# A change to a kernel

A Trainium2 kernel in Tile. Each change is traced through the code before it is run; then its result is given, and at the end why.

## The inputs

From the reference program:

~~~python
D_MODEL = 1024
BATCH = 1
SEQ = 1024
DEPTH = 1
CHUNK = 64
HEAD_DIM = 64
MIX_WIDTH = D_MODEL
A_HEADS = (MIX_WIDTH // 2) // HEAD_DIM
A_KV_HEADS = 2
A_GROUP = A_HEADS // A_KV_HEADS
A_WINDOW = 128
A_BAND_CHUNKS = -(-A_WINDOW // CHUNK) + 1
B_HEADS = (MIX_WIDTH - A_HEADS * HEAD_DIM) // HEAD_DIM
B_LEFT_CHUNKS = 8
B_BAND_CHUNKS = B_LEFT_CHUNKS + 1
B_MAX_REL = 128
D_FF = 4 * D_MODEL
EPS = 1e-6
NEG_INF = -1e30
QA_W = A_HEADS * HEAD_DIM
KA_W = A_KV_HEADS * HEAD_DIM
QB_W = B_HEADS * HEAD_DIM
PROJ_W = QA_W + 2 * KA_W + 3 * QB_W
kernel_name = "hybrid_swa_sink_chunk_relpos_block"
_drawn_inputs = setup_inputs
def setup_inputs(seed: int = 0) -> dict:
    key = jax.random.key(seed)
    ks = jax.random.split(key, 13)
    f32 = jnp.float32
    def nrm(k, shape, scale):
        return jax.random.normal(k, shape, f32) * scale
    return {
        "x": nrm(ks[0], (BATCH, SEQ, D_MODEL), 1.0),
        "norm1_g": 1.0 + nrm(ks[1], (DEPTH, D_MODEL), 0.02),
        "w_in": nrm(ks[2], (DEPTH, D_MODEL, PROJ_W), D_MODEL ** -0.5),
        "sinks_a": nrm(ks[3], (DEPTH, A_HEADS), 0.5),
        "rel_bias_b": nrm(ks[4], (DEPTH, B_HEADS, 2 * B_MAX_REL + 1), 0.1),
        "out_norm_a_g": 1.0 + nrm(ks[5], (DEPTH, QA_W), 0.02),
        "out_norm_b_g": 1.0 + nrm(ks[6], (DEPTH, QB_W), 0.02),
        "w_out": nrm(ks[7], (DEPTH, MIX_WIDTH, D_MODEL), MIX_WIDTH ** -0.5),
        "norm2_g": 1.0 + nrm(ks[8], (DEPTH, D_MODEL), 0.02),
        "w_ff1": nrm(ks[9], (DEPTH, D_MODEL, D_FF), D_MODEL ** -0.5),
        "w_ff2": nrm(ks[10], (DEPTH, D_FF, D_MODEL), D_FF ** -0.5),
        "final_norm_g": 1.0 + nrm(ks[11], (D_MODEL,), 0.02),
    }
def setup_inputs(seed=0):
    import zlib
    import numpy as np
    out = dict(_drawn_inputs(seed))
    spreads = {}
    factors = {'out_norm_a_g': 5.267, 'out_norm_b_g': 5.081, 'norm2_g': 3.961, 'final_norm_g': 2.823}
    for name, (base, spread) in spreads.items():
        noise = np.random.default_rng([zlib.crc32(name.encode()), seed]).standard_normal(out[name].shape)
        drawn = base * np.exp(spread * noise) if base else spread * noise
        out[name] = __import__('jax').numpy.asarray(drawn.astype(out[name].dtype))
    for name, factor in factors.items():
        out[name] = (out[name] * factor).astype(out[name].dtype)
    return out
~~~

## The kernel

This version passes the check below. Parts that the changes do not touch are left out, as marked.

~~~python
from contextlib import ExitStack
import concourse.bass as bass
import concourse.tile as tile
from concourse import mybir
from concourse._compat import with_exitstack
from concourse.masks import make_identity
F32 = mybir.dt.float32
F32R = mybir.dt.float32r
I32 = mybir.dt.int32
F16 = mybir.dt.float16
AF = mybir.ActivationFunctionType
ALU = mybir.AluOpType
PSUM = bass.MemoryType.PSUM
DRAM = bass.MemoryType.DRAM
P = 128
SEQ = 1024
D = 1024
NK = D // P
TB = SEQ // P
HALF = 512
DFF = 4096
NQ = DFF // (4 * P)
HD = 64
EPS = 1e-6
NEG = -1e30
# ... lines 26 to 29 left out
TST = 3
LOW_COLS = 256
GQ = 2
# ... lines 33 to 42 left out
ROWS_FROM = 0.3
POOL_NORM = ((1, 0), (1, 1))
EARLY = 7
P_UP = 14
# ... lines 47 to 54 stand in the diff
def kernel_body(
    ctx: ExitStack,
    tc: tile.TileContext,
    x: bass.AP,
# ... lines 59 to 68 left out
    w_out: bass.AP,
# ... lines 70 to 74 left out
):
    nc = tc.nc
    cp = ctx.enter_context(tc.tile_pool(name="cp", bufs=1))
    main = ctx.enter_context(tc.tile_pool(name="main", bufs=1))
    cv = ctx.enter_context(tc.tile_pool(name="cv", bufs=1))
    small = ctx.enter_context(tc.tile_pool(name="small", bufs=4))
# ... lines 81 to 83 left out
    def page(shape, name, dt=F32R):
        return main.tile(shape, dt, tag="pg", bufs=NPAGES, name=name)
    def stage(shape, name, dt=F32):
        return main.tile(shape, dt, tag="ws", bufs=3, name=name)
# ... lines 88 to 99 left out
    ogc = cv.tile([P, 8], F32, name="ogc")
# ... lines 101 to 104 left out
    def load(dst, src, mark=False):
        ins = nc.sync.dma_start(dst, src)
        if last_load[0] is not None:
            dep = mybir.DependencyInfo(mybir.DependencyClass.NoSync, mybir.DependencyReason.DATA)
            tc.add_manual_dep(ins.ins, last_load[0], dep, reason="program order")
        if mark:
            last_load[0] = ins.ins.name
    pe_order = {"on": False, "last": None}
    def pe(ins):
        if pe_order["on"]:
            if pe_order["last"] is not None:
# ... lines 116 to 118 left out
    class InOrder:
        def __init__(self, engine):
            self.engine, self.last = engine, None
        def __getattr__(self, op):
            def issue(*args, **kw):
                ins = getattr(self.engine, op)(*args, **kw)
                if self.last is not None:
# ... lines 126 to 130 left out
    def after(ins, mark=None, key=None):
        if mark:
            turned[mark] = ins.ins.name
        elif key in turned:
            dep = mybir.DependencyInfo(mybir.DependencyClass.NoSync, mybir.DependencyReason.DATA)
            tc.add_manual_dep(ins.ins, turned.pop(key), dep, reason="program order")
# ... lines 137 to 140 left out
    def split_l(engine, lo, full, hi):
        return engine.tensor_tensor(lo, full, f(hi), ALU.subtract)
    def rstd(ss, n, width, name, r=None, then=None, scale=None, eps=None):
        if r is None:
# ... lines 145 to 148 left out
        scale = 1.0 / (4 * n) if scale is None else scale
        nc.scalar.activation(u, ss, AF.Sqrt, bias=eps4 if eps is None else eps, scale=scale)
        if then is not None:
            nc.scalar.activation(warm, u[:, :1], then, scale=0.0)
        nc.vector.tensor_scalar(w, ss, scale, EPS / 4 if eps is None else eps, ALU.mult, ALU.add)
# ... lines 154 to 166 left out
    def in_turn(key, ins):
        if key is not None:
            if key in last_act:
                dep = mybir.DependencyInfo(mybir.DependencyClass.NoSync, mybir.DependencyReason.DATA)
                tc.add_manual_dep(ins.ins, last_act[key], dep, reason="program order")
            last_act[key] = ins.ins.name
    def load_weight(src, shape, name, low_engine, cuts=1, pieces=1):
        st = stage(shape, f"st_{name}")
        w = [page(shape, f"w{hl}_{name}") for hl in range(2)]
        key = "o" if name[0] == "o" else None
        def steps():
            n = shape[1] // cuts
            for i in range(0, shape[1], n):
                load(st[:, i : i + n], src[:, i : i + n])
                for j in range(i, i + n, n // pieces):
                    c = slice(j, j + n // pieces)
                    in_turn(key, nc.scalar.activation(w[0][:, c], st[:, c], AF.Copy))
                    width = shape[2] if len(shape) > 2 else 1
                    short = min(n // pieces, LOW_COLS // width) if low_engine is nc.gpsimd else n // pieces
                    for k in range(j, j + n // pieces, short):
                        c = slice(k, k + short)
                        split_l(low_engine, w[1][:, c], st[:, c], w[0][:, c])
                yield
        if cuts > 1:
            return w, steps()
        for _ in steps():
            pass
        return w
# ... lines 195 to 200 stand in the diff
    def bits_of(top, name, least=-90):
        nc.vector.tensor_scalar(top, top, 2.0**least, None, ALU.max)
        e = small.tile([P, 1], F32, tag="e", bufs=2, name=f"e_{name}")
        nc.vector.tensor_scalar(e.bitcast(I32), top.bitcast(I32), 0xFF << 23, None, ALU.bitwise_and)
# ... lines 205 to 208 left out
    def root_of_bits(e):
        i = e.bitcast(I32)
        nc.vector.tensor_scalar(i, i, float(1 << 23), 0.5, ALU.add, ALU.mult)
        nc.vector.tensor_scalar(i, i, 0xFF << 23, None, ALU.bitwise_and)
        nc.vector.tensor_scalar(i, i, 1.0, float(63 << 23), ALU.mult, ALU.add)
# ... lines 214 to 222 stand in the diff
        nc.vector.tensor_reduce(top, spread, mybir.AxisListType.X, ALU.max)
        return bits_of(top, name, least)
    ap_ = ExitStack()
    sp_ = ExitStack()
    sp = sp_.enter_context(tc.tile_pool(name="sp", bufs=1))
# ... lines 228 to 233 left out
    topA = cv.tile([P, 2], F32, name="topA")
# ... lines 235 to 237 left out
    gains = cv.tile([P, 8], F32, name="gains_o")
    owdn = cv.tile([P, 2], F32, name="owdn")
    g1c = cv.tile([P, 8], F32, name="g1c")
    R1 = page([P, SEQ], "R1", F32)
    nT = [[[page([P, 2, HALF], f"nT{t}{hl}{g}") for g in range(4)] for hl in range(2)] for t in range(2)]
    xs = {}
    def split_xT(t, k, src, gain, act=nc.scalar, dve=nc.vector):
        hi, lo = (nT[t][hl][k // 2][:, k % 2] for hl in range(2))
        act.activation(hi, src, AF.Copy, scale=gain)
        dve.scalar_tensor_tensor(lo, src, gain, f(hi), ALU.mult, ALU.subtract)
# ... lines 248 to 253 left out
    def load_start():
        ws = {kind: [page([P, NK, P], f"w{hl}_{name}") for hl in range(2)] for kind, _, name, _ in first_three}
        act, dve = InOrder(nc.scalar), InOrder(nc.vector)
        def split_w(kind, p, src, high, wait=False):
            hi, lo = (w[:, 2 * p : 2 * p + 2] for w in ws[kind])
            src = src.rearrange("p (a b) -> p a b", a=2)
            if high is dve:
                high.tensor_copy(hi, src)
            else:
                high.activation(hi, src, AF.Copy)
# ... lines 264 to 270 left out
        w0 = sp.tile([P, D], F32, tag="xr", bufs=4, name="w0")
# ... lines 272 to 291 left out
    def token_scales(t):
        ss = small.tile([P, 4], F32, tag="ss4", name=f"ss1_{t}")
        for b in range(4):
            tb = 4 * t + b
            xr = sp.tile([P, D], F32, tag="xr", bufs=4, name=f"xr{tb}")
            load(xr, x[tb * P : (tb + 1) * P, :], True)
            nc.scalar.activation(xr, xr, AF.Square, accum_out=ss[:, b : b + 1])
        rstd(ss, D, 4, f"n1_{t}", r1[:, 4 * t : 4 * t + 4], AF.Exp if t else None)
    def scales_along(t):
# ... lines 301 to 303 left out
        nc.scalar.activation(R1[:, t * HALF : (t + 1) * HALF], tp, AF.Copy)
# ... lines 305 to 308 left out
    def place(acc, kind, name, dst, t, low_engine, st=None, rest=None):
# ... lines 310 to 313 left out
        if st is not None:
            pass
        elif name == "vA":
            st = page([P, 2, HALF], f"ts_{name}_{t}")
        else:
            st = main.tile([P, 2, HALF], F32R, tag="tst", bufs=TST, name=f"ts_{name}_{t}")
        c = slice(t * HALF, (t + 1) * HALF)
        if kind == "v":
            nc.vector.tensor_tensor(f(st[:, 0]), acc, R1[:, c], ALU.mult)
            nc.vector.tensor_reduce(
                topA[:, t : t + 1], f(st[:, 0]), mybir.AxisListType.X, ALU.max, apply_absolute_value=True
            )
            return lambda *where: turn_v(st, name, dst, t, *where)
        if kind[0] == "q":
            nc.vector.scalar_tensor_tensor(f(st[:, 1]), acc, HD**-0.5, R1[:, c], ALU.mult, ALU.mult)
        else:
            nc.vector.tensor_tensor(f(st[:, 1]), acc, R1[:, c], ALU.mult)
        nc.scalar.activation(st[:, 0], f(st[:, 1]), AF.Copy)
        split_l(low_engine, st[:, 1], f(st[:, 1]), st[:, 0])
        def copies(heads):
            for hl in range(2):
                for s in heads:
                    src = f(st[s * HD : (s + 1) * HD, hl])
                    if kind == "q":
                        last = nc.sync.dma_start(f(dst[s][hl * HD : (hl + 1) * HD, c]), src)
                    else:
                        for rep in range(2):
                            last = nc.sync.dma_start(f(dst[2 * hl + s][rep * HD : (rep + 1) * HD, c]), src)
            return last.ins.name
        if rest is None:
            return copies(range(2))
        rest.append(lambda: copies((1,)))
        return copies((0,))
    def turn_v(st, name, dst, t, psum, tag, bufs):
        tp = psum.tile([P, 4, 2, HD], F32, tag=tag, bufs=bufs, name=f"vt_{name}_{t}")
        for b in range(4):
            transpose(tp[:, b].rearrange("p a c -> p (a c)"), f(st[:, 0, b * P : (b + 1) * P]), ident)
# ... lines 351 to 354 left out
    def keys_b(acc, kind, name, dst, t, low_engine):
# ... lines 356 to 365 left out
        split = name == "qB3"
# ... lines 367 to 379 left out
    def values_b(acc, name, dst, t):
# ... lines 381 to 385 left out
        st = halves[name]
# ... lines 387 to 389 left out
        st = st.rearrange("p a b -> p (a b)")
        top, e, up, down = (small.tile([P, 1], F32, tag=f"v{i}", bufs=2, name=f"{i}_{name}") for i in ("top", "e", "up", "down"))
        nc.vector.tensor_reduce(top, st, mybir.AxisListType.X, ALU.max, apply_absolute_value=True)
# ... lines 393 to 418 left out
    def in_proj(c0, kind, name, dst, new, w=None, ts=range(2)):
# ... lines 420 to 422 left out
        for t in ts:
            acc = aps.tile([P, HALF], F32, tag="w", bufs=2, name=f"ip_{name}_{t}")
            for k in range(NK):
                project(acc, w, t, (k,))
                if k == NK - 1:
                    if t == 0 and new is not None:
# ... lines 429 to 440 left out
    KA, VA, Q = new_k("A"), new_v("A"), new_q("A0")
# ... lines 442 to 447 left out
    fb = page([P, 3, 2 * P], "b_A0", F32)
    load(fb[:, 2], dist)
# ... lines 450 to 452 left out
    load(psink, sinks.partition_broadcast(P))
    load(ogc, og)
    def first_acc(n, t):
        return sps.tile([P, HALF], F32, tag=f"ip{n}{t}", bufs=1, name=f"ip_{first_three[n][2]}_{t}")
    def first_place(n, t, acc):
        kind, _, name, dst = first_three[n]
        st = None
        if kind != "v":
            st = page([P, 2, HALF], f"ts_{name}_{t}") if t else sp.tile([P, 2, HALF], F32R, tag="xs", bufs=7, name=f"ts_{name}_{t}")
        return place(acc, kind, name, dst, t, nc.vector, st, rest if kind == "k" else None)
# ... lines 463 to 476 left out
    rest.pop()()
# ... lines 478 to 489 left out
    rest.pop()()
# ... lines 491 to 493 left out
    aps = ap_.enter_context(tc.tile_pool(name="aps", bufs=1, space=PSUM, reuse_waits="tile"))
    group_ps = [ExitStack()]
    group_ps.append(group_ps[0].enter_context(tc.tile_pool(name="psA", bufs=1, space=PSUM, reuse_waits="tile")))
    def banks_of_b():
        if group_ps[0] is not ap_:
            group_ps[0].close()
            group_ps[:] = [ap_, ap_.enter_context(tc.tile_pool(name="psB", bufs=1, space=PSUM, reuse_waits="tile"))]
        return group_ps[1]
    at = ap_.enter_context(tc.tile_pool(name="at", bufs=1, reuse_waits="tile"))
# ... lines 503 to 505 left out
    def pool_of_b():
        if not only_b:
            only_a.close()
            only_b.append(ap_.enter_context(tc.tile_pool(name="atB", bufs=1, reuse_waits="tile")))
        return only_b[0]
    bias_b = [at.tile([P, 5 * P], F32, name=f"b_B{s}") for s in range(2)]
# ... lines 512 to 516 left out
        return pool.tile([P, k * P], F32, tag="P", bufs=3, name=name)
    def window(kind, i):
        nb = min(i, 1 if kind == "A" else 4) + 1
# ... lines 520 to 533 left out
    def exponentials(kind, i, bias, init, S, pr, nm, sm):
        k0, n = window(kind, i)
        w = (2 if kind == "A" else 5) * P
# ... lines 537 to 543 left out
        nc.scalar.activation(pr, pr, AF.Exp, bias=nm, scale=-1.0, accum_out=sm)
        return k0, n, pr
    def stats(name):
        return [small.tile([P, 4], F32, tag=t, name=f"{t}_{name}") for t in ("nm", "sm", "rc")]
    def split_transposed(tp, T, lo, hi):
        after(nc.scalar.activation(T[:, 0, lo:hi], tp, AF.Copy), None, "ACT")
# ... lines 550 to 556 stand in the diff
            self.m = j if kind == "A" else 4 + j
            self.bias, self.out = [], {}
        def biases(self):
            if self.kind == "A" and self.j == 0:
                return first_bias
            if self.bias:
                return self.bias
# ... lines 564 to 570 stand in the diff
                nc.sync.dma_start(b, dist)
                nc.gpsimd.tensor_scalar(b, b, 2.0 ** -(h + 1), None, ALU.mult)
                self.bias.append(b)
            return self.bias
# ... lines 575 to 583 stand in the diff
            return self.out[t]
        def finish(self, t):
            by_act = self.kind == "B" and self.m < 7
            if not by_act:
                self.squares(t, by_act)
            Y = self.out[t]
            if self.y is None:
                y = page([P, 2, HALF], f"y{t}_{self.m}", F16)
            else:
                if t == 0:
                    self.y.append(page([P, 2, 2, HALF], f"y_{self.m}", F16))
                y = self.y[0][:, t]
            nc.scalar.activation(y[:, 0], Y, AF.Copy)
# ... lines 597 to 603 stand in the diff
            Y = self.out[t]
            c = slice(t * HALF, (t + 1) * HALF)
            if self.j == 0 and t == 0:
                sq[self.kind] = page([P, SEQ], f"sq{self.kind}", F32)
            acc = sq[self.kind][:, c]
            down = self.V[1] if self.kind == "B" else None
            if self.j == 0 and by_act:
                nc.scalar.activation(acc, Y, AF.Square, scale=down)
            elif self.j == 0:
                nc.gpsimd.tensor_tensor(acc, Y, Y, ALU.mult)
            elif self.m == 7 and t == 1:
                y2 = page([P, HALF], f"y2{t}_{self.m}", F32)
                nc.scalar.activation(y2, Y, AF.Square, scale=down)
                nc.vector.tensor_tensor(acc, acc, y2, ALU.add)
            else:
                y2 = page([P, HALF], f"y2{t}_{self.m}", F32)
                if self.kind == "B":
                    nc.scalar.activation(y2, Y, AF.Square, scale=down)
# ... lines 622 to 624 left out
    class UnitA:
        def __init__(self, pair, i0):
            self.pair, self.i0, self.name = pair, i0, f"A{pair.j}_{i0}"
# ... lines 628 to 632 left out
        def score(self, s):
# ... lines 634 to 639 left out
            for b in range(2):
                scores("A", self.i0 + b, p.Q[s], p.K[j // 2 :: 2], S[:, b : b + 1])
            for b in range(2):
                c = slice(2 * s + b, 2 * s + b + 1)
                self.P[b, s] = exponentials(
                    "A", self.i0 + b, p.biases()[s], nsink[:, h : h + 1],
# ... lines 646 to 650 left out
            for s in range(2):
                c = slice(2 * s, 2 * s + 2)
# ... lines 653 to 658 left out
        def turn(self, u):
            if group_ps[0] is ap_:
                tp = aps.tile([P, HALF], F32, tag="w", bufs=2, name=f"pt_{self.name}_{u}")
# ... lines 662 to 672 left out
        def apply(self, u):
            p = self.pair
            if u == 0:
                self.av = aps.tile([P, 2, 2, P], F32, tag="av", bufs=2, name=f"av_{self.name}")
# ... lines 677 to 690 left out
            c = slice(self.i0 % 4 * P, (self.i0 % 4 + 2) * P)
            v = lambda a: a.rearrange("p (a b) -> p a b", a=2)
            for s in range(2):
                y = v(ym[s * HD : (s + 1) * HD, c])
                nc.scalar.activation(y, self.av[HD:, :, s, :], AF.Copy, scale=upA[HD:])
                nc.vector.scalar_tensor_tensor(y, self.av[:HD, :, s, :], upA[:HD], y, ALU.mult, ALU.add)
            if self.i0 % 4 == 2:
                p.finish(self.i0 // 4)
    defer, pairs_b, ends = [], [], []
    class UnitB:
# ... lines 701 to 707 left out
        def score(self, b):
            p, h = self.pair, self.h
            if b == 0:
                self.nm, self.sm, self.rc = stats(self.name)
                banks_of_b()
                pool, cols = (pool_of_b(), 40) if self.t else (at, 20)
                self.G = pool.tile([P, cols, P], F16, tag=f"T16_{self.t}", bufs=2, name=f"G_{self.name}")
            c = slice(b, b + 1)
            S = group_ps[1].tile([P, 2, 512], F32, tag="S", bufs=2, name=f"S_{self.name}_{b}")
            pt = at.tile([P, 5 * P], F32, tag="P", bufs=3, name=f"P_{self.name}_{b}")
            scores("B", self.i0 + b, p.Q[self.s], p.K[self.s :: 2], S)
            if defer:
                defer.pop(0)[1]()
# ... lines 721 to 740 stand in the diff
            self.at[self.i0 + b] = (at - k0, n // P)
            at = (at - PLACES[self.t][b - b % 2 if self.t or b > 1 else 1]) * P
            return H[:, at : at + n], H[:, at + n : at + 2 * n], q, self.rc[:, b : b + 1]
        def upper(self, b0, H):
            c = slice(b0, b0 + 2)
            nc.vector.tensor_scalar(self.sm[:, c], self.sm[:, c], 2.0**-P_UP, None, ALU.mult)
            nc.vector.reciprocal(self.rc[:, c], self.sm[:, c])
            for b in (b0, b0 + 1):
                hi, _, q, rc = self.pieces(b, H)
                nc.scalar.activation(hi, q, AF.Copy, scale=rc)
        def lower(self, b0, H):
            for b in (b0, b0 + 1):
                hi, lo, q, rc = self.pieces(b, H)
                nc.vector.scalar_tensor_tensor(lo, q, rc, hi, ALU.mult, ALU.subtract)
            o = PLACES[self.t][b0 if self.t or b0 else 1]
# ... lines 756 to 761 stand in the diff
        def apply(self, kb):
            p = self.pair
            first, last = kb == self.kbs[0], kb == self.kbs[-1]
            if first:
                while any(q[0] is self for q in defer):
                    defer.pop(0)[1]()
                self.av = aps.tile([P, HALF], F32, tag="av", bufs=2, name=f"av_{self.name}")
# ... lines 769 to 782 left out
            ends.append(self.end)
        def end(self):
            p = self.pair
            y = p.rows(self.t)[self.s * HD : (self.s + 1) * HD]
            nc.scalar.activation(y, self.av[HD:], AF.Copy, scale=2.0**-Y_DOWN)
            nc.vector.scalar_tensor_tensor(y, self.av[:HD], 2.0**-Y_DOWN, y, ALU.mult, ALU.add)
# ... lines 789 to 816 stand in the diff
            matmul(ps[:, tb : tb + 1], sq[kind][:, tb * P : (tb + 1) * P], ones, start=True, stop=True)
        if kind == "B":
            return rstd(ps, HALF, TB, f"g{kind}", r)
        v, r, q = (small.tile([P, TB], F32, tag=f"{t}gA", bufs=1, name=f"{t}gA") for t in "vrq")
# ... lines 821 to 825 left out
            nc.gpsimd.tensor_scalar(q, q, -0.5, 1.5, ALU.mult, ALU.add)
            nc.gpsimd.tensor_tensor(r, r, q, ALU.mult)
        nc.vector.tensor_scalar(r, r, dnA, owdn[:, :1], ALU.mult, ALU.mult)
        return r
# ... lines 830 to 846 stand in the diff
        y = ys[q][:, tb // 4, :, tb % 4 * P : (tb % 4 + 1) * P]
        mm3(ps, (y[:, 0], y[:, 1]), [v[:, c] for v in ws[q]], q == 0, q == 3)
    class Filler:
# ... lines 850 to 852 left out
        def add(self, name, work, started=False):
            self.queue.append([name, work, started])
        def ready(self, n):
            for item in self.queue[:n]:
                if not item[2] and (item[0] != "out" or item is self.queue[0]):
# ... lines 858 to 864 left out
        def step(self):
            while self.queue:
# ... lines 867 to 870 left out
                except StopIteration:
                    self.queue.pop(0)
        def steps(self, n):
            self.due += n
            while self.due >= 1:
                self.due -= 1
                self.step()
        def finish(self, name):
            while any(q[0] == name for q in self.queue):
                self.step()
    def interleave(unit, nexts, n_fill, fill_first):
        rows = len(unit.second)
        at_row = NEXT_AT.get((rows, len(nexts)), [n * rows // len(nexts) for n in range(len(nexts))])
        done = 0
        for r, work in enumerate(unit.second):
            work()
            if fill_first:
                fill.steps(n_fill / rows)
            while done < len(nexts) and at_row[done] <= r:
# ... lines 890 to 893 left out
    def interleave_b(unit, nexts, n_fill):
        rows = len(unit.second)
# ... lines 896 to 899 left out
        for k, (at, kind, n) in enumerate(sorted(events)):
            fill.steps(n_fill * (at - spent))
            spent = at
            (unit.second if kind else nexts)[n]()
            if ends and (k == 0 or unit is units[-1][0] and k == len(events) - 1):
                ends.pop()()
        fill.steps(n_fill * (1 - spent))
        while defer and not todo:
            defer.pop(0)[1]()
    def out_proj_a():
        ys, ws = [], []
        for m in range(4):
            ws.append(out_weight(m))
# ... lines 913 to 918 stand in the diff
            for n in range(8):
                q, dh = (n // 2, n % 2) if tb == 0 else (n % 4, n // 4)
                c = slice(dh * HALF, (dh + 1) * HALF)
                if q == 0:
                    ps[dh] = aps.tile([P, HALF], F32, tag="w", bufs=2, name=f"op_A_{tb}_{dh}")
                out_proj_step(ps[dh], ys, ws, q, tb, c)
# ... lines 925 to 927 left out
                if q == 3:
                    o = main.tile([P, HALF], F32, tag="tst", bufs=TST, name=f"o{tb}_{dh}")
                    nc.scalar.activation(o, ps[dh], AF.Copy, scale=rA[:, tb : tb + 1])
# ... lines 931 to 934 left out
    units, y67 = [], [[], []]
    fill.add("A1", ahead_A1, True)
    for j in range(4):
        if j > 1:
            fill.add(f"A{j}", in_proj(QA0 + j * P, "q", f"qA{j}", Qs[j], new_q))
        pair = Pair("A", j, Qs[j], KA, VA)
        units += [(UnitA(pair, i0), f"A{j}", A_FILL) for i0 in range(0, TB, 2)]
    for j in range(4):
# ... lines 943 to 951 left out
        pairs_b.append(pair)
        units += [(UnitB(pair, s, t), f"B{j}", B_FILL[4 * j + 2 * t + s]) for t in range(2) for s in range(2)]
    fill.add("out", out_proj_a())
    ahead = []
    def look_ahead(n):
        while len(ahead) < n and todo:
            unit, name, _ = todo.pop(0)
            fill.finish(name)
            ahead.append(unit)
            yield from unit.first
    todo = list(units)
    ys, ws = [], []
    for n, piece in enumerate(look_ahead(LOOK_AHEAD)):
        piece()
        fill.steps(START_FILL)
        if n == 1:
# ... lines 968 to 987 stand in the diff
            interleave(unit, nexts, n_fill, ahead and ahead[-1].name[0] == "B")
        else:
            interleave_b(unit, nexts, n_fill)
    fill.finish("out")
    rB = small.tile([P, TB], F32, tag="rB", bufs=1, name="rB")
    ys[2:] = [y67[0][0], y67[1][0]]
# ... lines 994 to 1004 left out
    def page16(shape, name, alloc=None):
        return (alloc or page)(shape, name, F16)
    class Top:
        def __init__(self, name, slot, n):
            self.name, self.slot, self.n, self.count = name, slot, n, 0
            self.cols = small.tile([P, 8], F32, tag="tops", bufs=4, name=f"tops_{name}")
        def column(self):
            self.count += 1
            return self.cols[:, self.count - 1 : self.count]
# ... lines 1014 to 1018 left out
        def gather(self):
            assert self.count == self.n
            self.top = small.tile([P, 1], F32, tag="top", bufs=3, name=f"top_{self.name}")
            nc.vector.tensor_reduce(self.top, self.cols[:, : self.n], mybir.AxisListType.X, ALU.max)
        def spread(self):
            self.all = mps.tile([P, P], F32, tag="tp", bufs=2, name=f"all_{self.name}")
            transpose(self.all, self.top.to_broadcast([P, P]), ident)
        def write(self):
            queue[0].dma_start(tops[self.slot].rearrange("a p -> p a"), self.top)
# ... lines 1028 to 1030 left out
        def bits(self, least=-90):
            top = small.tile([P, 1], F32, tag="topall", bufs=3, name=f"topall_{self.name}")
            nc.vector.tensor_reduce(top, self.all, mybir.AxisListType.X, ALU.max)
            return bits_of(top, self.name, least)
        def bits_of_root(self, least):
            return root_of_bits(self.bits(2 * least))
    def pair_psum(name):
        return mps.tile([P, 2, HALF], F32, tag="ab", bufs=3, name=name)
    g2b = mp.tile([P, D], F32, tag="gb", name="g2b")
    nc.sync.dma_start(g2b, norm2_g.partition_broadcast(P))
    xdown, xscale, xeps = (scale_tile(t, "", 1) for t in ("xdown", "xscale", "xeps"))
    def scale_of_x():
        top = small.tile([P, 1], F32, tag="top", bufs=3, name="top_x")
        nc.vector.tensor_reduce(top, g2b, mybir.AxisListType.X, ALU.max, apply_absolute_value=True)
        e = bits_of(top, "x", -40)
# ... lines 1046 to 1048 left out
        nc.vector.tensor_scalar(xscale, xscale, 1.0 / (4 * D), None, ALU.mult)
    opb = {}
    def out_proj_b(tb, qs):
        if 0 in qs:
            opb[tb] = pair_psum(f"op_B_{tb}")
        for q in qs:
            for dh in range(2):
                out_proj_step(opb[tb][:, dh], ys, ws, q, tb, slice(dh * HALF, (dh + 1) * HALF))
            turn()
    rows = {}
    def residual(tb):
        h = hres[tb]
        ps = flat(opb.pop(tb))
# ... lines 1062 to 1064 left out
        return rstd(ss, D, 1, f"n2_{tb}", scale=xscale, eps=xeps)
    def rows2(tb, r=None):
        if r is None:
            r = residual(tb)
        h = hres.pop(tb)
# ... lines 1070 to 1072 left out
        else:
            rows[tb] = page([P, 2, HALF], f"n2_{tb}", F32)
# ... lines 1075 to 1077 left out
    def turn():
        if turns:
            for work in turns.pop(0):
                work()
    def part(n):
        return slice(n * 2 * P, (n + 1) * 2 * P)
# ... lines 1084 to 1090 left out
    def operand(p, n, g, src, engine):
# ... lines 1092 to 1094 left out
        nc.scalar.activation(hi, src, AF.Copy)
        engine.tensor_tensor(lo, src, hi, ALU.subtract)
    def first_half(d, n, g):
# ... lines 1098 to 1100 left out
        nc.scalar.activation(full, turned(0, d, n, g), AF.Copy)
        operand(1 + d, n, g, full, pool)
    def second_half(n, g):
        if g not in S:
            F[2, g] = page([P, 2, HALF], f"F2{g}", F32)
            S[g] = [(page if g else page2)([P, 2, HALF], f"S{i}_{g}", F32) for i in range(4)]
        a11, _, a22 = (F[d, g][:, :, part(n)] for d in range(3))
        nc.scalar.activation(a22, turned(1, 1, n, g), AF.Copy)
# ... lines 1109 to 1111 left out
        dve.tensor_tensor(s3, a11, a21, ALU.subtract)
# ... lines 1113 to 1122 left out
        turns.append([lambda f=f, a=a: f(*a) for f, *a in works])
# ... lines 1124 to 1178 left out
    def split(full, name, engine, alloc, up=None):
        w = alloc(name)
        w = [w[:, hl] for hl in range(2)]
        if up is not None and engine is pool:
            nc.scalar.activation(full, full, AF.Copy, scale=up)
            up = None
        nc.scalar.activation(w[0], full, AF.Copy, scale=1.0 if up is None else up)
        if up is None:
            engine.tensor_tensor(w[1], full, w[0], ALU.subtract)
        else:
            engine.scalar_tensor_tensor(w[1], full, up, w[0], ALU.mult, ALU.subtract)
        return w
# ... lines 1191 to 1205 left out
    def product1(n, p):
# ... lines 1207 to 1216 left out
        for u in range(2):
            cols = slice(u * P, (u + 1) * P)
# ... lines 1219 to 1237 left out
        top = topf[n][:, {3: 0, 7: 1, 2: 2, 4: 3}[p] :][:, :1]
# ... lines 1239 to 1259 left out
        top, col = topf.pop(n), topu[n // GQ].column()
# ... lines 1261 to 1279 left out
    for tb, r in enumerate([residual(0), residual(1)]):
        rows2(tb, r)
    load1(0)
    for tb in range(2, TB):
        if tb in (3, 5):
# ... lines 1285 to 1295 left out
        if tb in (2, 3):
# ... lines 1297 to 1299 left out
        if tb in (4, 5):
            prepare1(0, tb - 3, tb - 4)
        if tb in (3, 4):
# ... lines 1303 to 1391 left out
    for at, (n, p) in enumerate(order1):
# ... lines 1393 to 1399 left out
        for work in chores.get((n, p), ()):
# ... lines 1401 to 1434 left out
    fps = ctx.enter_context(tc.tile_pool(name="fps", bufs=1, space=PSUM, reuse_waits="tile"))
# ... lines 1436 to 1438 left out
    banks, gains = {}, []
# ... lines 1440 to 1463 left out
    def final(tb, dve, act, first=None):
# ... lines 1465 to 1470 left out
        def square(dst, src, name, base):
            ss = small.tile([P, 1], F32, tag="ssf", bufs=6, name=f"ssf_{tb}_{name}")
            act.activation(dst, src, AF.Square, scale=down if scaled and name != "1" else 1.0, accum_out=ss)
            if name == "last":
                act.activation(u, ss, AF.Sqrt, bias=base, scale=1.0 / (4 * D))
# ... lines 1476 to 1479 left out
        def base_of(ss, to, base):
            dve.tensor_scalar(to, ss, 1.0 / (4 * D), EPS / 4 if base is None else base, ALU.mult, ALU.add)
            return to
        ss, to = square(tmp[:, cs[1]], h[1], "1", None)
# ... lines 1484 to 1489 left out
        else:
            for m in range(2):
                c = slice(m * 2 * P, (m + 1) * 2 * P)
# ... lines 1493 to 1507 left out
        if tb < 7:
            g = gains[0] if first is None else gfb
# ... lines 1510 to 1513 left out
        for j in range(2):
            if tb in (5, 6) and j:
                yield
            if j:
                act.activation(tmp[:, cs[1]], tmp[:, cs[1]], AF.Copy, scale=r)
# ... lines 1519 to 1522 left out
    for at, (g, p, n) in enumerate(order2[:-GQ]):
# ... lines 1524 to 1537 left out
        if at in (1, 3, 9):
# ... lines 1539 to 1544 left out
        if (g, p) == (NQ // GQ - 1, 3) and n % GQ == GQ - 1:
            gains.append(fps.tile([P, D], F32, tag=f"{'ab'[1 ^ g % 2]}0", bufs=1, name="gains"))
            nc.scalar.activation(gains[0], gfb, AF.Copy)
        if (g, p) == (NQ // GQ - 1, 7):
# ... lines 1549 to 1552 left out
            for _ in range(4):
                for work in two:
                    next(work)
# ... lines 1556 to 1559 left out
    for work in finals:
        next(work)
    ends, rest = [], h
    def end_bank(tag):
        m = len(ends)
        ends.append(fps.tile([P, 2 * P], F32, tag=tag, bufs=1, name=f"end{m}"))
        in_order[1].activation(ends[m], rest[:, 2 * m * P : 2 * (m + 1) * P], AF.Copy, scale=up)
    end_bank(f"{'ab'[1 ^ g % 2]}1")
    def last_product(ps, q, cols):
        for n in range(n0, n0 + GQ):
            (uh, ul), (wh, wl) = ops2[n, p]
            c = slice(q * P, (q + 1) * P)
            for i in range(2):
                mm3(ps, (uh[:, i, c], ul[:, i, c]), (wh[:, i, cols], wl[:, i, cols]), False, n > n0 and i == 1, True)
# ... lines 1574 to 1579 left out
    last_product(banks["a"][0][:, 0], 0, slice(0, HALF))
# ... lines 1581 to 1583 left out
    last_product(banks["a"][1][:, 0], 2, slice(0, HALF))
# ... lines 1585 to 1588 left out
    last_product(onto, 1, slice(0, HALF))
    steps(2, 2, 1, 2)
    last_product(ends[0], 3, slice(0, 2 * P))
    steps(3, 1, 3, 1)
    last_product(ends[1], 3, slice(2 * P, HALF))
    steps(3, 3, 1, 3, 3, 3)
_INS = [
    "x", "xT", "first", "first_w", "second", "start", "w_in", "sinks_a", "relb", "dist", "og", "w_out", "norm2_g", "w_ff1", "w_ff2", "final_norm_g",
]
def _lay_out(inputs):
    import numpy as np
    a = {n: np.ascontiguousarray(v) for n, v in inputs.items()}
    rel = a["rel_bias_b"][0]
# ... lines 1602 to 1607 stand in the diff
    og = np.concatenate([a["out_norm_a_g"][0], a["out_norm_b_g"][0]]).reshape(8, 128).T
    xT = a["x"][0].T.reshape(8, 128, 2, 512).transpose(2, 0, 1, 3)
    w_in = a["w_in"][0].reshape(8, 128, -1, 128).transpose(2, 1, 0, 3)
    cols = {"k": w_in[KA0 // P], "q": w_in[QA0 // P], "v": w_in[VA0 // P]}
    def two(kind, p):
        return cols[kind][:, 2 * p : 2 * p + 2].reshape(128, 256)
# ... lines 1614 to 1619 left out
    lay = {
        "x": a["x"][0], "xT": xT[1], "first": first, "first_w": first_w, "second": xT[0, 1], "start": start, "w_in": w_in, "sinks_a": a["sinks_a"][0],
        "relb": band, "dist": d, "og": og, "w_out": a["w_out"][0], "norm2_g": a["norm2_g"][0],
# ... lines 1623 to 1625 left out
def build(arrays):
    import concourse.bacc as _bacc
    nc = _bacc.Bacc("TRN2", target_bir_lowering=False, num_devices=1, dynamic_dma_scratch_size=512)
    args = [nc.dram_tensor(f"in_{n}_dram", arrays[n].shape, F32, kind="ExternalInput").ap() for n in _INS]
    args.append(nc.dram_tensor("out_0_dram", (SEQ, D), F32, kind="ExternalOutput").ap())
# ... lines 1631 to 1633 left out
def kernel(**inputs):
# ... lines 1635 to 1638 left out
    return r.results[0]["out_0_dram"].reshape(1, SEQ, D)
~~~

## The check

Each version is built for the chip and then run in the instruction-level simulator with its race detector on. The run must end, and the outputs must be finite and agree with the reference within bounds. A version can fail by a data race, a semaphore race, a deadlock, NaN or inf, wrong values, a read of memory that it has not written, or a refusal by the build. The simulator fills memory that was never written with NaN and refuses most reads of bytes that still belong to an earlier tile. Tile gives a tile its slot at its first write; tiles of one tag take their slots in the order in which the code first writes them, while other ready work may be reordered; a deadlock over slots is found when the kernel is built. The race detector takes semaphore waits and drains, with what follows from them, as order. Queue order serves between TensorE's matmuls and transposes, except in the row-tile case below; on another engine it does not order a compute instruction's write after an earlier compute instruction's read, whatever the distance. It also counts as data races, when nothing orders them, two engines on one PSUM bank and 32-partition quadrant, reads included; two matmuls from different row tiles of one tiling mode into one bank and quadrant; and two Pool instructions in which different Q7 cores both read or both write the same 16 partitions, the cores being counted from each operand's start partition. A wait on an engine's compute instruction covers its earlier compute instructions. Most reads of SBUF or PSUM bytes last written under another tensor's name are refused, padding included.

## Change 1, to the kernel above

~~~diff
--- before.py
+++ after.py
@@ -47,8 +47,8 @@
 PLACES = ((4, 0, 6, 12), (0, 10, 20, 30))
 V_UP = 13
 Y_UP, Y_DOWN, O_UP = 13, 14, 12
-BOUND_AT = 2
-SPREAD_B = "B7_0"
+BOUND_A, PIECES_A, BOUND_B = 3, 8, 12
+SPREAD_A, SPREAD_B = (9, 10), ("B7_0", "B6_1")
 PAD = 40
 X_UP, W_UP, U_UP = 7, 12, 11
 @with_exitstack
@@ -195,6 +195,7 @@
     def dram(shape, name, dt=F32):
         return dp.tile(shape, dt, tag=name, name=name)
     yd = dram([6, P, 2, 2, HALF], "yd", F16)
+    wod = dram([4, P, 2, D], "wod", F16)
     hB = [dram([P, 2, D], f"hB{n}") for n in range(TB // 2)]
     tops = [dram([1, P], f"top{n}") for n in range(NQ + NQ)]
     ud = [[dram([P, 2, HALF], f"ud{n}_{p}") for p in range(1, 8)] for n in range(NQ)]
@@ -214,9 +215,11 @@
         return e
     def scale_tile(tag, name, bufs):
         return small.tile([P, 1], F32, tag=tag, bufs=bufs, name=f"{tag}_{name}")
-    def bits_over(cols, name, psum, tag, bufs, least):
+    def top_over(cols, name):
         top = scale_tile("gtop", name, 2)
         nc.vector.tensor_reduce(top, cols, mybir.AxisListType.X, ALU.max)
+        return top
+    def bits_over(top, name, psum, tag, bufs, least):
         spread = psum.tile([P, P], F32, tag=tag, bufs=bufs, name=f"all_{name}")
         transpose(spread, top.to_broadcast([P, P]), ident)
         top = scale_tile("gall", name, 2)
@@ -550,7 +553,12 @@
         low = split_l(nc.vector, T[:, 1, lo:hi], tp, T[:, 0, lo:hi])
         after(low, None, "DVE")
         turned["low"] = low.ins.name
-    sq = {}
+    sq, late = {}, []
+    def issue_late(units):
+        while late and late[0][0] >= units:
+            late.pop(0)[1]()
+        for work in late:
+            work[0] += 1
     class Pair:
         def __init__(self, kind, j, Q, K, V, y=None):
             self.kind, self.j, self.Q, self.K, self.V, self.y = kind, j, Q, K, V, y
@@ -564,7 +572,6 @@
             for s in range(2):
                 if self.kind == "B":
                     self.load_bias(s)
-                    self.mask_bias(s)
                     continue
                 h = 2 * self.j + s
                 b = atA.tile([P, 2 * P], F32, tag="bias", bufs=2, name=f"b_A{h}")
@@ -575,9 +582,6 @@
         def load_bias(self, s):
             nc.sync.dma_start(bias_b[s], relb[2 * self.j + s])
             self.bias.append(bias_b[s])
-        def mask_bias(self, s):
-            nc.gpsimd.memset(bias_b[s][:HD, 5 * P - HD :], NEG)
-            nc.gpsimd.memset(bias_b[s][HD:, :HD], NEG)
         def rows(self, t):
             if t not in self.out:
                 self.out[t] = at.tile([P, HALF], F32, tag="Y", bufs=2, name=f"Y{self.m}_{t}")
@@ -597,7 +601,7 @@
             low = nc.vector if (self.m, t) == (7, 1) else nc.gpsimd
             low.tensor_tensor(y[:, 1], Y, y[:, 0], ALU.subtract)
             if self.y is None:
-                nc.sync.dma_start(yd[self.m, :, t], y)
+                late.append([0, lambda: nc.sync.dma_start(yd[self.m, :, t], y)])
             if by_act:
                 self.squares(t, by_act)
         def squares(self, t, by_act):
@@ -721,20 +725,17 @@
             self.P[b] = exponentials("B", self.i0 + b, p.biases()[self.s], BIG, S, pt, self.nm[:, c], self.sm[:, c])
             if defer:
                 defer.pop(0)[1]()
-            if b % 2:
-                self.next_bias(b == 1)
+            if b == 1:
+                self.next_bias()
             if b % 2:
                 H = at.tile([P, 20 * P], F16, tag="P16", bufs=3, name=f"H_{self.name}_{b}")
                 defer.append((self, lambda: self.upper(b - 1, H)))
                 defer.append((self, lambda: self.lower(b - 1, H)))
-        def next_bias(self, load):
+        def next_bias(self):
             s, j = 1 - self.s, self.pair.j + self.s
             if self.s != self.t or j in (0, 4):
                 return
-            if load:
-                pairs_b[j].load_bias(s)
-            else:
-                pairs_b[j].mask_bias(s)
+            pairs_b[j].load_bias(s)
         def pieces(self, b, H):
             k0, n, q = self.P[b]
             at = PLACES[self.t][b]
@@ -756,6 +757,8 @@
             w = 20 if self.t else (14 if b0 else 6)
             nc.sync.dma_start_transpose(self.G[:, o : o + w], H[:, : w * P])
         def step(self, n):
+            if n == 2:
+                issue_late(0)
             self.apply(self.kbs[n])
         def span(self, kb):
             return range(max(kb, self.i0), min(kb + 4, self.i0 + 3) + 1)
@@ -789,28 +792,63 @@
             if self.s:
                 p.finish(self.t)
     def scale_of_y():
-        e = bits_over(topA, "yA", aps, "w", 2, -50)
+        e = bits_over(top_over(topA, "yA"), "yA", aps, "w", 2, -50)
         power(upA, e, -1.0, 254 + Y_UP)
         power(dnA, e, 1.0, -Y_UP)
         nc.vector.tensor_scalar(dnA2, dnA, dnA, 1.0 / HALF, ALU.mult, ALU.mult)
         nc.vector.tensor_tensor(og2, ogc, ogc, ALU.mult)
-    def scale_of_weights(group):
+    def factors(group):
         c = slice(4 * group, 4 * group + 4)
+        return c, (gains if group else ogc)[:, c]
+    def top_of_weights(group):
+        c, g = factors(group)
         t = small.tile([P, 4], F32, tag="wbound", bufs=2, name=f"wbound{group}")
-        g = ogc[:, c]
         if group:
-            g = gains[:, c]
             nc.vector.tensor_tensor(og2[:, c], g, g, ALU.mult)
         nc.vector.tensor_tensor(t, wsq[:, c], og2[:, c], ALU.mult)
-        e = root_of_bits(bits_over(t, f"o{group}", aps, "w", 2, -80))
+        return top_over(t, f"o{group}")
+    def scale_of_weights(group, top):
+        c, g = factors(group)
+        e = root_of_bits(bits_over(top, f"o{group}", aps, "w", 2, -80))
         up = scale_tile("oup", str(group), 2)
         power(up, e, -1.0, 254 + O_UP)
         power(owdn[:, group : group + 1], e, 1.0, -O_UP)
         nc.vector.tensor_scalar(gains[:, c], g, up, None, ALU.mult)
+    def load_wout(m, name):
+        st = stage([P, D], f"{name}{m}")
+        load(st, w_out[m * P : (m + 1) * P, :])
+        return st
     def bound_weights(m):
-        st = stage([P, D], f"bo{m}")
-        load(st, w_out[m * P : (m + 1) * P, :])
+        st = load_wout(m, "bo")
         return lambda: nc.scalar.activation(st, st, AF.Square, accum_out=wsq[:, m : m + 1])
+    def split_weights(m, st):
+        w = page([P, 2, D], f"w_o{m}", F16)
+        g = gains[:, m : m + 1]
+        for j in range(2):
+            c = slice(j * HALF, (j + 1) * HALF)
+            in_turn("o", nc.scalar.activation(w[:, 0, c], st[:, c], AF.Copy, scale=g))
+            nc.vector.scalar_tensor_tensor(w[:, 1, c], st[:, c], g, w[:, 0, c], ALU.mult, ALU.subtract)
+        return w
+    def pieces_of_weights(m):
+        st = load_wout(m, "so")
+        def split():
+            w = split_weights(m, st)
+            later.append(lambda: nc.sync.dma_start(wod[m], w))
+        return split
+    later, ahead2 = [], []
+    def weights_chores(n):
+        if later:
+            later.pop(0)()
+        if ahead2 and ahead2[0][0] <= n:
+            ahead2.pop(0)[1]()
+        for at, m0, work in ((BOUND_A, 0, bound_weights), (PIECES_A, 0, pieces_of_weights), (BOUND_B, 4, bound_weights)):
+            if 0 <= n - at < 4:
+                ahead2.append((n + 2, work(m0 + n - at)))
+        if n == SPREAD_A[0]:
+            tops_o[0] = top_of_weights(0)
+        if n == SPREAD_A[1]:
+            scale_of_weights(0, tops_o[0])
+    tops_o = {}
     def group_rstd(kind, psum, tag, bufs, r):
         ps = psum.tile([P, TB], F32, tag=tag, bufs=bufs, name=f"ss_{kind}")
         for tb in range(TB):
@@ -830,17 +868,16 @@
     nc.vector.tensor_scalar(nsink, psink, -1.0, None, ALU.mult)
     def load_y(m):
         y = page([P, 2, 2, HALF], f"y_{m}", F16)
-        nc.sync.dma_start(y, yd[m])
+        nc.sync.dma_start(y[:, 0], yd[m, :, 0])
         return y
+    def load_rest(m, y):
+        nc.sync.dma_start(y[:, 1], yd[m, :, 1])
     def out_weight(m):
-        st = stage([P, D], f"st_o{m}")
-        w = page([P, 2, D], f"w_o{m}", F16)
-        load(st, w_out[m * P : (m + 1) * P, :])
-        g = gains[:, m : m + 1]
-        for j in range(2):
-            c = slice(j * HALF, (j + 1) * HALF)
-            in_turn("o", nc.scalar.activation(w[:, 0, c], st[:, c], AF.Copy, scale=g))
-            nc.vector.scalar_tensor_tensor(w[:, 1, c], st[:, c], g, w[:, 0, c], ALU.mult, ALU.subtract)
+        if m < 4:
+            w = page([P, 2, D], f"w_r{m}", F16)
+            nc.sync.dma_start(w, wod[m])
+        else:
+            w = split_weights(m, load_wout(m, "st_o"))
         return w[:, 0], w[:, 1]
     hres = {}
     def out_proj_step(ps, ys, ws, q, tb, c):
@@ -913,6 +950,9 @@
             ys.append(load_y(m))
         yield
         for tb in range(TB):
+            if tb == 1:
+                for m in range(4):
+                    load_rest(m, ys[m])
             h = hres[tb] = page([P, D], f"h{tb}", F32)
             nc.sync.dma_start(h, x[tb * P : (tb + 1) * P, :])
             ps = {}
@@ -968,20 +1008,22 @@
             turn_last(aps, "w", 2)
         if n == 2:
             scale_of_y()
-    bound = None
     for n, (unit, name, n_fill) in enumerate(units):
-        if bound is not None:
-            bound()
-        bound = bound_weights(n - BOUND_AT) if 0 <= n - BOUND_AT < 8 else None
+        if unit.name[0] == "A" or n == 16:
+            issue_late(1)
+        weights_chores(n)
         if unit.name == "B2_0":
-            scale_of_weights(0)
             rA = group_rstd("A", aps, "w", 2, None)
-        if unit.name == SPREAD_B:
-            scale_of_weights(1)
+        if unit.name == SPREAD_B[0]:
+            tops_o[1] = top_of_weights(1)
+        if unit.name == SPREAD_B[1]:
+            scale_of_weights(1, tops_o[1])
         ahead.remove(unit)
         if unit is units[-1][0]:
             for m in range(4, 8):
                 ys.append(load_y(m) if m < 6 else y67[m - 6])
+                if m < 6:
+                    load_rest(m, ys[-1])
                 ws.append(out_weight(m))
         nexts = list(look_ahead(LOOK_AHEAD))
         if unit.name[0] == "A":
@@ -1602,6 +1644,8 @@
     far = np.repeat(rel[:, 256:], 512, axis=1)
     ext = np.concatenate([far, rel[:, 255:0:-1]], axis=1)
     band = np.stack([ext[:, 127 - p : 127 - p + 640] for p in range(128)], axis=1)
+    band[:, :64, 576:] = NEG
+    band[:, 64:, :64] = NEG
     d = -np.abs(128 + np.arange(128)[:, None] - np.arange(256)[None, :]).astype(np.float32)
     d[:64, 192:] = NEG
     d[64:, :64] = NEG
~~~

### Trace

1. The diff, hunk by hunk.
 - Constants: `BOUND_A, PIECES_A, BOUND_B = 3, 8, 12`, `SPREAD_A = (9, 10)`, and a pair for `SPREAD_B`.
 - `wod`: DRAM tile `[4, P, 2, D]`, F16.
 - `top_over` split out of `bits_over`; the tag `gtop` stays.
 - `late`, `issue_late`: delayed stores of `yd`.
 - `mask_bias` and its two Pool memsets go; `_lay_out` writes NEG into `band`.
 - `next_bias` loads at `b == 1` only.
 - `UnitB.step` calls `issue_late(0)` at row 2.
 - `top_of_weights`, `scale_of_weights(group, top)`, `load_wout`, `split_weights`, `pieces_of_weights`, `weights_chores`: `wsq`, `og2`, `gains`, `owdn`, tag `ws` (3 slots), F16 pages.
 - `load_y` / `load_rest`: two halves of `y`. `out_weight(m < 4)` reads `wod`.
 - Main loop: `issue_late(1)`, `weights_chores(n)`, and the new spread points.

2. Bias masks. The removed memsets covered rows 0-63, columns 576-639 (`5 * P - HD`), and rows 64-127, columns 0-63. The host now sets `band[:, :64, 576:]` and `band[:, 64:, :64]`. `band` is `[heads, 128, 640]` from `np.stack`, a fresh writable array, and its partition axis is the second. The regions match, and the load DMA writes every byte of the tile. With the memsets go a Pool write after the load and a wait of the readers on Pool; the readers now depend on the DMA alone, which Tile tracks. Equivalent.

3. Delayed `yd` stores. There are 16 A units (n = 0..15), then 16 B units (16..31). Pair A0, t = 0 finishes in the unit with `i0 = 2`, n = 1; its entry has count 0. At n = 2 the test `0 >= 1` fails and the count becomes 1; at n = 3 the store is issued. Pair A3, t = 1 finishes during n = 15, is raised to 1 at n = 16, and goes out at row 2 of the first B unit by `issue_late(0)`. The lambda binds `y`, `t` and `self` of that one call of `finish`, so no loop variable moves under it.

4. Can a load of `yd` come before its store? For m = 5, t = 1, the last unit is n = 23, its `end` runs in unit 24, and row 2 of that unit issues the store. The load for m = 4, 5 is at the last unit, n = 31. The A pairs' loads stand in `out_proj_a`, last in the fill queue; half 1 is loaded only at `tb == 1`. The pacing lines of the fill are partly left out, so its exact start cannot be dated, but nothing printed places it before n = 16.

5. Halves of `y`. At `tb == 0` only `y[:, 0]` is read (`tb // 4` is 0). `load_rest` writes `y[:, 1]` before `tb = 4` reads it. For m = 4, 5 the `load_rest` call follows at once. These reads have their writers.

6. `weights_chores`, the `wsq` bounds. BOUND_A runs at n = 3..6 with due times 5..8. Each call first pops one due entry, then appends. Pops: n = 5 (m 0), 6 (m 1), 7 (m 2), 8 (m 3). `top_of_weights(0)` at n = 9 reads `wsq[:, 0:4]`, all written by n = 8. `og2` is written in `scale_of_y` during the opening look-ahead. Order is right here.

7. `weights_chores`, the split pieces. PIECES_A = 8: at n = 8, after the pop of bound 3, `pieces_of_weights(0)` loads the stage and appends `(10, split)`. At n = 9 the head is due at 10, so nothing pops; `(11, split)` is appended. At n = 10, which line runs first, the split or the scale?
 The body order is `if ahead2 and ahead2[0][0] <= n: ahead2.pop(0)[1]()`, then the `for` loop, and only at the end `if n == SPREAD_A[1]: scale_of_weights(0, tops_o[0])`. Since 10 <= 10, `split` for m = 0 runs first. It calls `split_weights(0, st)`, which takes `g = gains[:, 0:1]` and issues `activation(w[:, 0, c], st[:, c], AF.Copy, scale=g)` and `scalar_tensor_tensor(..., g, ...)`.

8. Who writes `gains[:, 0:1]` before that? `gains = cv.tile([P, 8], F32, name="gains_o")` is only declared. The one printed writer is `nc.vector.tensor_scalar(gains[:, c], g, up, None, ALU.mult)` in `scale_of_weights`, with c = 0:4 for group 0. The sole call for group 0 is the later line of this same n = 10 call; the old call at `B2_0` is removed. Group 1 comes far later and writes columns 4:8. `factors(0)` reads `ogc`, not `gains`. The rebinding `banks, gains = {}, []` stands much later in the body and does not touch this. A hidden initial write is conceivable among the omitted lines, but nothing printed shows one, and the earlier code needed none, as it scaled before any `out_weight`.

9. Can scheduling rescue it? Tile derives dependencies from code order, so the read is recorded before the write, and the later write of `gains` becomes a write after a read; it is held behind the ScalarE and VectorE reads rather than ahead of them. The read therefore meets bytes that nothing wrote, in a tile that has had no first write. For m = 1, 2, 3 (n = 11, 12, 13) the scale is in place; only m = 0 is affected.

10. The rest, briefly. `ws` stages: at n the entry of n-2 is popped before the new load, so at most three are live, equal to 3 slots; pieces (due 10..13) and BOUND_B (due 14..17) never share a turn. `later` stores `wod[0..3]` at n = 11..14. `top_of_weights(1)` falls at `B7_0` and its scale at the later name `B6_1`, or in whichever order the unit names (left out) give. Pair 7's weights split at n = 31, so an order by t within a pair decides it; the name format is not shown. The operands of `split_weights` are SBUF with a `[P, 1]` pointer scalar, legal on both engines.

11. Weighing. The read of `gains[:, 0:1]` at n = 10 before its only writer is fixed by code order and met on every schedule. The likely first report is the read of unwritten memory; if it were let through, NaN in `w_o0` would follow. Forecast: a read of never-written memory.

Verdict before the run: it reads memory that it has not written, or goes out of bounds (chance of passing: 4 in 100).

### Result

The version read memory that it had not written, or went out of bounds.

~~~text
RuntimeError: Attempt to read data for sbuf tensor gains_o_187 (id: 22) accessed memory that's uninitialized
~~~

## Trying a fix

Steps 7 to 9 found this fault. `gains_o_187` (id 22) is the tile `gains_o`: at n = 10 `split` for m = 0 reads its column 0 before `scale_of_weights(0, tops_o[0])` writes it. Scaling first within that call keeps every other turn.

~~~diff
--- before.py
+++ after.py
@@ -838,4 +838,6 @@
     later, ahead2 = [], []
     def weights_chores(n):
+        if n == SPREAD_A[1]:
+            scale_of_weights(0, tops_o[0])
         if later:
             later.pop(0)()
@@ -847,6 +849,4 @@
         if n == SPREAD_A[0]:
             tops_o[0] = top_of_weights(0)
-        if n == SPREAD_A[1]:
-            scale_of_weights(0, tops_o[0])
     tops_o = {}
     def group_rstd(kind, psum, tag, bufs, r):
~~~

At n = 10 the scale now writes columns 0 to 3 of `gains` before the first `split`, and its top was taken at n = 9. No further tile or slot is used; `split` takes no PSUM tile, so the order in tag `w` stays. The remaining risk is a second fault past this early stop: a race on stores or loads of `wod` and `yd`, or the spread points of group 1, whose unit names rest on left-out lines. A pass is likelier. Chance of passing: 85 in 100.

The patched version passed the check.

The run confirms that the order inside the call for n = 10 was the fault; the patched version was not run on a chip. The patch cures it: the write of `gains` now precedes its first reader. It gives up no printed part of the change; the m = 0 split only gains the wait that it needs. With the lines of change 1 in their own order, `SPREAD_A = (9, 9)` would also scale before n = 10. `PIECES_A = 9` would put the first split at n = 11, after the scale, but the load of its last piece would then share n = 12 with the first of `BOUND_B`. Neither was run.

## Why change 1 failed

Tile takes a tile's dependencies from code order: a read gets its values from writes that stand before it, and a later write can only be held behind it.

Before the change, columns 0 to 3 of `gains` were scaled at `B2_0`, and their readers stood in `out_weight`, called for m below 4 from `out_proj_a`, last in the fill queue; likely that place, whose pacing is left out, kept them later.

By the code a chip would be harmed too (not run): stale SBUF bytes would scale the m = 0 weights that go to `wod[0]`.

The trace in hindsight. Steps 7 to 9 decided it, and they hold when recounted, as do the splits at n = 11, 12 and 13 after the scale.

Step 8 left open an unseen initial write; the message settles that there was none. Step 11's variant, NaN in `w_o0`, did not come first. Step 4 rested on fill pacing that is left out, and step 10 on `UnitB` names that are left out. Step 10's count of three `ws` stages also covers only the chores: `load_weight` takes stages of the same tag. The patched version keeps all these places unaltered, so the check found no fault there; that says nothing about a chip.

To carry over. When work is queued with a due step and its scale is computed at a fixed step, compute the first due step: it must not come before the scale's step, and where the two coincide, read which call stands first in the body.
